# A change to a kernel

A Trainium2 kernel in Tile. Each change is traced through the code before it is run; then its result is given, and at the end why.

## The inputs

From the reference program:

~~~python
D_MODEL = 1024
BATCH = 1
SEQ = 1024
DEPTH = 1
NSA_HEADS = 8
NSA_KV_GROUPS = 2
NSA_HEAD_DIM = 64
CMP_LEN = 32
CMP_STRIDE = 16
CMP_HIDDEN = 128
SLC_LEN = 64
N_SELECT = 16
WINDOW = 512
Q_BLOCK = 128
FORCE_SCORE = 1e4
HGRN_HEADS = 4
HGRN_KEY_DIM = 128
HGRN_VAL_DIM = 128
HGRN_CHUNK = 64
D_FF = -(-8 * D_MODEL // (3 * 256)) * 256
RMS_EPS = 1e-6
NSA_WIDTH = NSA_HEADS * NSA_HEAD_DIM
NSA_KV_WIDTH = NSA_KV_GROUPS * NSA_HEAD_DIM
HGRN_KEY_WIDTH = HGRN_HEADS * HGRN_KEY_DIM
HGRN_VAL_WIDTH = HGRN_HEADS * HGRN_VAL_DIM
MIX_WIDTH = NSA_WIDTH + HGRN_VAL_WIDTH
IN_SIZES = (NSA_WIDTH,) + (NSA_KV_WIDTH,) * 6 + (3 * NSA_HEADS, HGRN_KEY_WIDTH, HGRN_KEY_WIDTH, HGRN_VAL_WIDTH, HGRN_VAL_WIDTH)
IN_WIDTH = sum(IN_SIZES)
kernel_name = 'nsa_hgrn2_hybrid_layer'
_drawn_inputs = setup_inputs
def setup_inputs(seed: int = 0) -> dict:
    key = jax.random.key(seed)
    k = jax.random.split(key, 17)
    f32 = jnp.float32
    dh = NSA_HEAD_DIM
    def nrm(kk, shape, scale):
        return jax.random.normal(kk, shape, f32) * scale
    return {
        'x': nrm(k[0], (BATCH, SEQ, D_MODEL), 1.0),
        'norm_mix': 1.0 + nrm(k[1], (DEPTH, D_MODEL), 0.02),
        'w_in': nrm(k[2], (DEPTH, D_MODEL, IN_WIDTH), D_MODEL ** -0.5),
        'q_norm': 1.0 + nrm(k[3], (DEPTH, dh), 0.02),
        'k_norm': 1.0 + nrm(k[4], (DEPTH, 3, dh), 0.02),
        'cmp_pos_k': nrm(k[5], (DEPTH, CMP_LEN, dh), 0.5),
        'cmp_pos_v': nrm(k[6], (DEPTH, CMP_LEN, dh), 0.5),
        'cmp_k_w1': nrm(k[7], (DEPTH, CMP_LEN * dh, CMP_HIDDEN), (CMP_LEN * dh) ** -0.5),
        'cmp_k_w2': nrm(k[8], (DEPTH, CMP_HIDDEN, dh), CMP_HIDDEN ** -0.5),
        'cmp_v_w1': nrm(k[9], (DEPTH, CMP_LEN * dh, CMP_HIDDEN), (CMP_LEN * dh) ** -0.5),
        'cmp_v_w2': nrm(k[10], (DEPTH, CMP_HIDDEN, dh), CMP_HIDDEN ** -0.5),
        'hgrn_lb_logits': nrm(k[11], (DEPTH + 1, HGRN_KEY_WIDTH), 0.5),
        'hgrn_o_norm': 1.0 + nrm(k[12], (DEPTH, HGRN_VAL_DIM), 0.02),
        'w_out': nrm(k[13], (DEPTH, MIX_WIDTH, D_MODEL), MIX_WIDTH ** -0.5),
        'norm_ffn': 1.0 + nrm(k[14], (DEPTH, D_MODEL), 0.02),
        'w_gate_up': nrm(k[15], (DEPTH, D_MODEL, 2 * D_FF), D_MODEL ** -0.5),
        'w_down': nrm(k[16], (DEPTH, D_FF, D_MODEL), D_FF ** -0.5),
    }
def setup_inputs(seed=0):
    import zlib
    import numpy as np
    out = dict(_drawn_inputs(seed))
    spreads = {}
    factors = {'norm_mix': 4.07,
     'q_norm': 8.0,
     'k_norm': 8.0,
     'cmp_pos_k': 2.792,
     'hgrn_o_norm': 7.136,
     'norm_ffn': 13.1,
     'cmp_pos_v': 4.645}
    for name, (base, spread) in spreads.items():
        noise = np.random.default_rng([zlib.crc32(name.encode()), seed]).standard_normal(out[name].shape)
        drawn = base * np.exp(spread * noise) if base else spread * noise
        out[name] = jnp.asarray(drawn.astype(out[name].dtype))
    for name, factor in factors.items():
        out[name] = (out[name] * factor).astype(out[name].dtype)
    return out
~~~

## The kernel

This version passes the check below. Parts that the changes do not touch are left out, as marked.

~~~python
from contextlib import ExitStack
import concourse.bass as bass
import concourse.tile as tile
from concourse import mybir
from concourse._compat import with_exitstack
from concourse.masks import make_identity
F32 = mybir.dt.float32
F32R = mybir.dt.float32r
BF16 = mybir.dt.bfloat16
I32 = mybir.dt.int32
U8 = mybir.dt.uint8
AF = mybir.ActivationFunctionType
OP = mybir.AluOpType
AX = mybir.AxisListType
PSUM = bass.MemoryType.PSUM
P = 128
D = 1024
T = 1024
NT = T // P
NK = D // P
DH = 64
HEADS = 8
GROUPS = 2
NCMP = 63
D_FF = 2816
NF = D_FF // P
EPS = 1e-6
FILL = 6.5
PRE = 4
EXTRA = 1
LATE = 4
KEEP = 2
C_Q, C_KC, C_VC, C_KS, C_VS, C_KW, C_VW, C_G, C_HQ, C_HF, C_HI, C_HG = (
    0, 512, 640, 768, 896, 1024, 1152, 1280, 1304, 1816, 2328, 2840)
@with_exitstack
def hybrid_layer(ctx: ExitStack, tc: tile.TileContext, x, x_t, par, w_in, k_norm, pos_k, pos_v,
                 ck_w1, ck_w2, cv_w1, cv_w2, w_out, norm_ffn, w_gu, w_down, cst, hmask, out):
    nc = tc.nc
    V, A, G, PE = nc.vector, nc.scalar, nc.gpsimd, nc.tensor
    const = ctx.enter_context(tc.tile_pool(name="const", bufs=1))
    small = ctx.enter_context(tc.tile_pool(name="small", bufs=2))
    big = ctx.enter_context(tc.tile_pool(name="big", bufs=1))
    wring = ctx.enter_context(tc.tile_pool(name="wring", bufs=8))
    raw = ctx.enter_context(tc.tile_pool(name="raw", bufs=3))
    ps = ctx.enter_context(tc.tile_pool(name="ps", bufs=1, space=PSUM))
    acc_n = [0]
    def acc():
        acc_n[0] ^= 1
        return ps.tile([P, 512], F32, name=f"a{acc_n[0]}", tag=f"a{acc_n[0]}", bufs=1)
    def ps_s():
        return ps.tile([P, 1024], F32, name="ps_s", tag="S", bufs=2)
    six = [0, None]
    def bank6():
        six[0] = (six[0] + 1) % 6
        if six[0] < 2:
            return acc()
        if six[0] % 2 == 0:
            six[1] = ps_s()
        return six[1][:, 512 * (six[0] % 2):512 * (six[0] % 2) + 512]
    def ps_t():
        return ps.tile([P, 512], F32, name="ps_t", tag="T", bufs=2)
    def wpages():
        return (raw.tile([P, 1024], F32, name="wraw", tag="r"), wring.tile([P, 1024], F32R, name="whi", tag="w"),
                wring.tile([P, 1024], F32R, name="wlo", tag="w"))
    def rpage():
        return raw.tile([P, 1024], F32, name="rpage", tag="r")
    def split(hi, lo, src, gain=None):
        if gain is None:
            A.activation(hi, src, AF.Copy)
            V.tensor_tensor(lo, src, hi.bitcast(F32), op=OP.subtract)
        else:
            A.activation(hi, src, AF.Copy, scale=gain)
            V.scalar_tensor_tensor(lo, src, gain, hi.bitcast(F32), op0=OP.mult, op1=OP.subtract)
    def mm3(o, ah, al, bh, bl, first, last):
        PE.matmul(o, ah, bh, start=first, stop=False)
        PE.matmul(o, ah, bl, start=False, stop=False)
        PE.matmul(o, al, bh, start=False, stop=last)
    def rsqrt(y, ss, n, scale, eps, parts=P):
        v = small.tile([P, 64], F32, name="rs_v", tag="rs_v")[:parts, :n]
        t = small.tile([P, 64], F32, name="rs_t", tag="rs_t")[:parts, :n]
        V.tensor_scalar(v, ss, scale, eps, op0=OP.mult, op1=OP.add)
        V.tensor_scalar(t.bitcast(I32), v.bitcast(I32), 1, None, op0=OP.logical_shift_right)
        V.tensor_scalar(y.bitcast(I32), t.bitcast(I32), -1, 0x5F3759DF, op0=OP.mult, op1=OP.add)
        for _ in range(3):
            V.tensor_tensor(t, y, y, op=OP.mult)
            V.scalar_tensor_tensor(t, t, -0.5, v, op0=OP.mult, op1=OP.mult)
            V.scalar_tensor_tensor(y, t, 1.5, y, op0=OP.add, op1=OP.mult)
    ident = const.tile([P, P], F32, name="ident")
    make_identity(nc, ident)
    identb = const.tile([P, P], BF16, name="identb")
    V.tensor_copy(identb, ident)
    par_t = const.tile([P, 18], F32, name="par_t")
    gains = const.tile([P, 24], F32, name="gains")
    lb_a = const.tile([P, 4], F32, name="lb_a")
    lb_b = const.tile([P, 4], F32, name="lb_b")
    gmx = par_t[:, 10:18]
    og = gains[:, 0:1]
    gq = gains[:, 1:2]
    hT_h = big.tile([P, NK, T], F32R, name="hT_h", tag="A1")
    hT_l = big.tile([P, NK, T], F32R, name="hT_l", tag="A2")
    kv1 = big.tile([P, NK, T], F32, name="kv1", tag="KV")
    rs_b = kv1[:, 7, :]
    vtok = kv1[:, 0:4, :].rearrange("p a (b e) -> p (a b) e", b=2)
    p12 = ExitStack()
    gpool = p12.enter_context(tc.tile_pool(name="gpool", bufs=1))
    cmask = gpool.tile([P, 1024], BF16, name="cmask")
    kc_st = gpool.tile([P, 256], F32R, name="kc_st")
    vc_st = gpool.tile([P, GROUPS, P], F32R, name="vc_st")
    vc_up = gpool.tile([P, GROUPS, P], F32R, name="vc_up")
    valid = gpool.tile([P, 1], F32, name="valid")
    kgain = gpool.tile([P, 3, DH], F32, name="kgain")
    gates = gpool.tile([P, NT, 24], F32, name="gates")
    rs_q = gpool.tile([P, 64], F32, name="rs_q")
    rsx = gpool.tile([P, NT], F32, name="rsx")
    rsh = gpool.tile([P, NT], F32, name="rsh")
    mixers = ExitStack()
    gmix = gpool.tile([P, 4, T], F32, name="gmix")
    qtok = gpool.tile([P, NT, 512], F32, name="qtok")
    xpool = mixers.enter_context(tc.tile_pool(name="xpool", bufs=1))
    hm = xpool.tile([P, 7, 2, 64], U8, name="hm")
    swap = xpool.tile([P, P], F32, name="swap")
    G.memset(swap, 0.0)
    G.affine_select(swap, swap, pattern=[[1, P]], compare_op=OP.not_equal, fill=1.0, base=1 - P, channel_multiplier=1)
    w_in3 = w_in[0].rearrange("(c p) n -> p c n", p=P)
    def in_load(cols, ncols, c0, c1):
        pages = [w[:, :(c1 - c0) * ncols].rearrange("p (c n) -> p c n", n=ncols) for w in wpages()]
        o = 0
        for s, w in cols:
            nc.sync.dma_start(pages[0][:, :, o:o + w], w_in3[:, c0:c1, s:s + w])
            o += w
        return c0, c1, *pages
    def in_split(loaded, ncols):
        parts = {}
        for c0, c1, r, hi, lo in loaded:
            split(hi, lo, r)
            for c in range(c0, c1):
                parts[c] = (hi[:, c - c0, :], lo[:, c - c0, :])
        return parts
    def in_units(cols, ncols, cuts=(0, 4, 8)):
        parts = {}
        for c0, c1 in zip(cuts, cuts[1:]):
            parts.update(in_split([in_load(cols, ncols, c0, c1)], ncols))
        return parts
    def tok_group(parts, ncols, evac, order=range(NT), bank=acc):
        for t in order:
            a = bank()
            for c in range(NK):
                wh, wl = parts[c]
                mm3(a[:, :ncols], hT_h[:, c, t * P:(t + 1) * P], hT_l[:, c, t * P:(t + 1) * P], wh, wl,
                    c == 0, c == NK - 1)
            evac(t, a)
    def tok_group4(parts, ncols, evac, order, bank):
        banks = [bank() for _ in order]
        for c0 in (0, 4):
            for a, t in zip(banks, order):
                for c in range(c0, c0 + 4):
                    wh, wl = parts[c]
                    mm3(a[:, :ncols], hT_h[:, c, t * P:(t + 1) * P], hT_l[:, c, t * P:(t + 1) * P], wh, wl,
                        c == 0, c == NK - 1)
                if c0:
                    evac(t, a)
    def dim_tile(parts, j, evac):
        for hf in range(2):
            a = acc()
            sl = slice(hf * 512, (hf + 1) * 512)
            for c in range(NK):
                wh, wl = parts[c]
                mm3(a, wh[:, j * P:(j + 1) * P], wl[:, j * P:(j + 1) * P], hT_h[:, c, sl], hT_l[:, c, sl],
                    c == 0, c == NK - 1)
            evac(hf, a)
    def norm_stats(src, junk):
        ss = small.tile([P, 1], F32, name="n_ss", tag="n_ss")
        rs = small.tile([P, 1], F32, name="n_rs", tag="n_rs", bufs=NT)
        A.activation(junk, src, AF.Square, accum_out=ss)
        rsqrt(rs, ss, 1, 1.0 / D, EPS)
        return rs
    with tc.tile_pool(name="p0", bufs=1) as p0:
        ones = p0.tile([P, 1], F32, name="ones")
        V.memset(ones, 1.0)
        ssx = p0.tile([P, NT], F32, name="ssx")
        nc.sync.dma_start(par_t, par)
        def x_stats(t):
            xn = p0.tile([P, D], F32, name="xn", tag="xn", bufs=2)
            nc.sync.dma_start(xn, x[0, t * P:(t + 1) * P, :])
            A.activation(xn, xn, AF.Square, accum_out=ssx[:, t:t + 1])
        six[0], six[1] = 1, None
        banks = [ps_t(), acc(), acc(), ps_t()] + [bank6() for _ in range(4)]
        for c in range(NK):
            xt = p0.tile([P, T], F32, name="xt", tag="xt", bufs=3)
            if c % 2 == 0:
                r, hi, lo = (w.rearrange("p (two n) -> p two n", two=2) for w in wpages())
            cuts = (0, 512, T) if c == 0 else (0, T)
            for a, b in zip(cuts, cuts[1:]):
                nc.sync.dma_start(xt[:, a:b], x_t[c * P:(c + 1) * P, a:b])
                if a == 0 and c < 2:
                    nc.sync.dma_start(r[:, c], w_in3[:, c, C_HI:C_HI + 512])
                elif a == 0 and c % 2 == 0:
                    nc.sync.dma_start(r, w_in3[:, c:c + 2, C_HI:C_HI + 512])
                split(hT_h[:, c, a:b], hT_l[:, c, a:b], xt[:, a:b], gmx[:, c:c + 1])
                if a == 0:
                    split(hi[:, c % 2], lo[:, c % 2], r[:, c % 2])
            for t in range(NT):
                mm3(banks[t], hT_h[:, c, t * P:(t + 1) * P], hT_l[:, c, t * P:(t + 1) * P], hi[:, c % 2], lo[:, c % 2],
                    c == 0, c == NK - 1)
                if c == NK - 1:
                    A.activation(vtok[:, t, :], banks[t], AF.Copy)
        for t in range(NT):
            x_stats(t)
        rsqrt(rsx, ssx, NT, 1.0 / D, EPS)
        V.tensor_scalar(rsh, rsx, 0.5, None, op0=OP.mult)
        for k in range(2):
            pt = ps_t()
            for t in range(4):
                PE.transpose(pt[:, t * P:(t + 1) * P], rsx[:, 4 * k + t:4 * k + t + 1].broadcast_to([P, P]), ident)
            A.activation(rs_b[:, 512 * k:512 * (k + 1)], pt, AF.Copy)
        for t in range(NT):
            G.tensor_scalar(vtok[:, t, :], vtok[:, t, :], rsx[:, t:t + 1], ones, op0=OP.mult, op1=OP.mult)
        c0 = p0.tile([P, 1024], F32, name="c0", tag="xn", bufs=2)
        nc.sync.dma_start(c0, cst[:, 0:1024])
        V.tensor_copy(cmask, c0)
        nc.sync.dma_start(valid, cst[:, 1024:1025])
        c1 = p0.tile([P, 1024], F32, name="c1", tag="xn", bufs=2)
        nc.sync.dma_start(c1[:, :896], hmask)
        V.tensor_copy(hm.rearrange("p l e n -> p (l e n)"), c1[:, :896])
        nc.sync.dma_start(kgain, k_norm.broadcast_to([P, 3, DH]))
        V.tensor_scalar(og, par_t[:, 8:9], 0.5, None, op0=OP.mult)
        V.tensor_scalar(gq, par_t[:, 9:10], 0.125, None, op0=OP.mult)
        l0, l1, mx, e, den = par_t[:, 0:4], par_t[:, 4:8], gains[:, 4:8], gains[:, 8:16], gains[:, 16:20]
        V.tensor_tensor(mx, l0, l1, op=OP.max)
# ... lines 230 to 236 left out
        V.tensor_scalar(lb_b, lb_b, 0.5, 0.5, op0=OP.mult, op1=OP.add)
    def across(first, dims):
        return bass.AP(tensor=first.tensor, offset=first.offset, ap=[list(first.ap[0])] + dims)
    def hgrn_head(h, hp, fp, qp, kp):
# ... lines 241 to 245 left out
        a3 = At.rearrange("p (c t) -> p c t", c=NT)
        V.tensor_tensor(a3, sd.rearrange("p (c t) -> p c t", c=NT),
                        ident[:, None, :].broadcast_to([P, NT, P]), op=OP.mult)
        V.tensor_tensor(qp, qp, fp, op=OP.mult)
# ... lines 250 to 273 left out
        tot = small.tile([P, NT], F32, name="tot", tag="tot")
# ... lines 275 to 293 left out
        ss = small.tile([P, NT], F32, name="o_ss", tag="o_ss")
        rs = small.tile([P, NT], F32, name="o_rs", tag="o_rs")
# ... lines 296 to 298 left out
        V.tensor_tensor(rs, rs, rsx, op=OP.mult)
# ... lines 300 to 306 left out
    def queries(k, order=range(NT), parts=None):
        def ev(t, a):
            A.activation(qtok[:, t, k * 256:(k + 1) * 256], a[:, :256], AF.Copy, scale=rsx[:, t:t + 1])
        parts = parts or in_units([(C_Q + 256 * k, 256)], 256)
        tok_group(parts, 256, ev, order)
        return parts
    with tc.tile_pool(name="hg", bufs=2) as hp:
        def gate_pair(h):
            gparts = in_units([(C_HG + h * P, 256)], 256)
            def ev_g(t, a):
                o = gmix[:, h:h + 2, t * P:(t + 1) * P]
                a3 = a[:, 0:256].rearrange("p (h n) -> p h n", h=2)
                A.activation(o, a3, AF.Tanh, scale=rsh[:, t:t + 1])
                V.scalar_tensor_tensor(o, o, 1.0, a3, op0=OP.add, op1=OP.mult)
            tok_group(gparts, 256, ev_g)
        def head(h):
            fp = hp.tile([P, T], F32, name="fp")
            qp = hp.tile([P, T], F32, name="qp")
            kp = hp.tile([P, T], F32, name="kp")
            parts = in_units([(C_HQ + h * P, P), (C_HF + h * P, P)], 256)
            def ev_q(hf, a):
                sl = slice(hf * 512, (hf + 1) * 512)
                V.tensor_tensor(qp[:, sl], a, rs_b[:, sl], op=OP.mult)
                A.activation(kp[:, sl], qp[:, sl], AF.Tanh, scale=0.5)
                V.scalar_tensor_tensor(qp[:, sl], kp[:, sl], 1.0, qp[:, sl], op0=OP.add, op1=OP.mult)
            def ev_f(hf, a):
                sl = slice(hf * 512, (hf + 1) * 512)
                V.tensor_tensor(fp[:, sl], a, rs_b[:, sl], op=OP.mult)
                A.activation(fp[:, sl], fp[:, sl], AF.Tanh, scale=0.5)
                V.tensor_scalar(kp[:, sl], fp[:, sl], -1.0, 1.0, op0=OP.mult, op1=OP.add)
                V.tensor_scalar(kp[:, sl], kp[:, sl], lb_a[:, h:h + 1], None, op0=OP.mult)
                V.tensor_scalar(fp[:, sl], fp[:, sl], lb_a[:, h:h + 1], lb_b[:, h:h + 1], op0=OP.mult, op1=OP.add)
            dim_tile(parts, 0, ev_q)
            dim_tile(parts, 1, ev_f)
            hgrn_head(h, hp, fp, qp, kp)
        gate_pair(0)
        head(0)
        head(1)
        gate_pair(2)
        head(2)
        head(3)
        def ev_c(t, a):
            A.activation(kcv[t // 4].rearrange("p (t n) -> p t n", n=256)[:, t % 4], a[:, 0:256], AF.Copy,
                         scale=rsx[:, t:t + 1])
        kcv = kv1[:, 4, :], kv1[:, 7, :]
        tok_group(in_units([(C_KC, 256)], 256), 256, ev_c)
        queries(0)
    dram = ctx.enter_context(tc.tile_pool(name="dram", bufs=1, space=bass.MemoryType.DRAM))
    x1_d = dram.tile([T, D], F32, name="x1_d")
    act_d = dram.tile([D_FF, T], F32, name="act_d")
    hq = [(t, n) for t in range(NT) for n in range(2)]
    def out_half(k0):
        parts = []
        for c in range(k0, k0 + 4):
            r, hi, lo = wpages()
            nc.sync.dma_start(r, w_out[0, c * P:(c + 1) * P, :])
            split(hi, lo, r)
            parts.append((hi, lo))
        return parts
    def out_tile(parts, t, n, mh, ml, bank):
        sl = slice(n * 512, (n + 1) * 512)
        a = bank()
        for c in range(4):
            wh, wl = parts[c]
            mm3(a, mh[:, c * P:(c + 1) * P], ml[:, c * P:(c + 1) * P], wh[:, sl], wl[:, sl], c == 0, c == 3)
        V.tensor_tensor(x1[:, t, sl], a, x1[:, t, sl], op=OP.add)
    def mixhl():
        return rpage().bitcast(F32R).rearrange("p (two n) -> p two n", two=2)
    def bank_f():
        return ps.tile([P, 512], F32, name="a1", tag="a1", bufs=1)
    mixed = {}
    def mix_parts(src):
        m = mixhl()
        mh, ml = (m[:, i].rearrange("p (c n) -> p c n", c=4) for i in range(2))
        V.tensor_copy(mh, src)
        V.tensor_tensor(ml, src, mh.bitcast(F32), op=OP.subtract)
        return m[:, 0], m[:, 1]
    def hgrn_out(t, n, bank=bank_f):
        if n == 0 and t:
            mixed[t] = mix_parts(gmix[:, :, t * P:(t + 1) * P])
        out_tile(w_b, t, n, *mixed[t], bank)
    with tc.tile_pool(name="cp", bufs=1) as cp:
        kcn = cp.tile([P, GROUPS, P], F32R, name="kcn")
# ... lines 390 to 393 left out
        def comp_gather(which):
            w1, w2, pos = ((ck_w1, ck_w2, pos_k), (cv_w1, cv_w2, pos_v))[which]
            w1t = cp.tile([P, 16, P], F32, name="w1t", tag="w1t")
            nc.sync.dma_start(w1t, w1[0].rearrange("(l p) n -> p l n", p=P))
            w2t = cp.tile([P, DH], F32, name="w2t", tag="w2t", bufs=2)
            nc.sync.dma_start(w2t, w2[0])
            post = cp.tile([16, P], F32, name="post", tag="post")
            nc.sync.dma_start(post, pos[0].rearrange("(l two) d -> l (two d)", two=2))
            kk = cp.tile([P, 16, P], F32, name="kk", tag="kk")
# ... lines 403 to 405 left out
            def ev(hf, a):
                for g in range(GROUPS):
                    for odd in range(2):
                        src = a[g * DH:(g + 1) * DH, :].rearrange("p (n l two) -> p two l n", l=8, two=2)[:, odd]
                        k3 = kk[odd * DH:(odd + 1) * DH, :, g * NCMP:(g + 1) * NCMP]
                        n0, n1 = 32 * hf, min(32 * hf + 32, NCMP)
                        A.activation(k3[:, 0:8, n0:n1], src[:, :, 0:n1 - n0], AF.Copy)
                        m0 = max(n0 - 1, 0)
                        V.tensor_copy(k3[:, 8:16, m0:32 * hf + 31], src[:, :, m0 + 1 - n0:32])
# ... lines 415 to 427 left out
        def comp_gelu(ph):
            bias = cp.tile([P, 1], F32, name="bias", tag="bias", bufs=2)
            V.tensor_copy(bias, ph[:, 126:127])
            u = cp.tile([P, 128], F32, name="u", tag="u", bufs=2)[:, 0:126]
            w = cp.tile([P, 128], F32, name="w", tag="w", bufs=2)[:, 0:126]
# ... lines 433 to 440 left out
        def comp_out(which, w, w2t):
# ... lines 442 to 445 left out
            if which == 0:
                n = cp.tile([P, GROUPS, DH], F32, name="n", tag="post")
# ... lines 448 to 450 left out
                ss = cp.tile([P, 2], F32, name="ss", tag="ss")
                rs = cp.tile([P, 2], F32, name="rs", tag="rs")
# ... lines 453 to 462 left out
        def comp_keys():
            pk = ps_t()
            for g in range(GROUPS):
                PE.transpose(pk[:, g * P:(g + 1) * P], kcn[:, g, :].bitcast(F32), ident)
            V.tensor_copy(kc_st[:, 0:128].rearrange("p (g n) -> p g n", g=GROUPS),
                          pk[:, 0:256].rearrange("p (g n) -> p g n", g=GROUPS)[:, :, 0:64])
# ... lines 469 to 476 left out
        kv2 = big.tile([P, NK, T], F32R, name="kv2", tag="KV")
        kst = {(b, g): kv2[:, 2 * b + g, :] for b in range(2) for g in range(GROUPS)}
        vst = [kv2[:, 4 + 2 * b:6 + 2 * b, :].rearrange("p a (t g e) -> p (a t) g e", t=4, g=GROUPS) for b in range(2)]
        ssq = small.tile([P, 64], F32, name="ssq", tag="ssq", bufs=1)
        for t in range(NT):
            jq = cp.tile([P, 512], F32, name="jq", tag="kraw", bufs=2)
# ... lines 483 to 485 left out
        def keys_out(b, hf, kd):
            for g in range(GROUPS):
                pt = ps_t()
                for t in range(4):
                    PE.transpose(pt[:, t * P:(t + 1) * P], kd[:, t, g, :].bitcast(F32), ident)
                A.activation(kst[b, g][:, hf * 512:(hf + 1) * 512], pt, AF.Copy)
        turned = None
        for b in (1, 0):
            ncols = (256, 280)[b]
            parts = in_units([((C_KS, C_KW)[b], ncols)], ncols, ((0, 4, 8), (0, 3, 6, 8))[b])
            for hf in range(2):
                kraw = cp.tile([P, 4, GROUPS, DH], F32, name="kraw", tag="kraw", bufs=2)
                kd = cp.tile([P, 4, GROUPS, P], F32R, name="kd", tag=("w1t", "kk")[hf])
                def ev(t, a, b=b, kraw=kraw):
                    a3 = a[:, 0:256].rearrange("p (k g d) -> p k g d", k=2, g=GROUPS)
                    r1 = rsx[:, t:t + 1]
                    A.activation(kraw[:, t % 4], a3[:, 0], AF.Copy, scale=r1)
                    vh = vst[b][:, t, :, 0:DH]
                    A.activation(vh, a3[:, 1], AF.Copy, scale=r1)
                    V.scalar_tensor_tensor(vst[b][:, t, :, DH:P], a3[:, 1], r1, vh.bitcast(F32), op0=OP.mult,
                                           op1=OP.subtract)
                    if b == 1:
                        A.activation(gates[:, t, :], a[:, 256:280], AF.Tanh, scale=rsh[:, t:t + 1])
# ... lines 509 to 513 left out
                if b == 0 and hf == 1:
                    x1 = big.tile([P, NT, D], F32, name="x1", tag="A1")
# ... lines 516 to 525 left out
                ss = small.tile([P, 8], F32, name="k_ss", tag="k_ss")
                rs = small.tile([P, 8], F32, name="k_rs", tag="k_rs")
# ... lines 528 to 537 left out
        V.tensor_scalar(gates, gates, 0.5, 0.5, op0=OP.mult, op1=OP.add)
    mixers.close()
    pbig = big.tile([P, 8, 1024], F32, name="pbig", tag="A2")
    pflat = pbig.rearrange("p a n -> p (a n)")
    with tc.tile_pool(name="at", bufs=1) as at:
        g_bc = at.tile([P, D], F32, name="g_bc")
# ... lines 544 to 561 left out
        def bank_t():
            return bank4s() if free[0] else ps_t()
        turns = [0, None]
        def bank4s():
            turns[0] = (turns[0] + 1) % 4
            if turns[0] < 2:
                return ps_t()
            if turns[0] == 2:
                turns[1] = ps_s()
            return turns[1][:, 512 * (turns[0] - 2):512 * (turns[0] - 1)]
        def bank_o():
            return ps.tile([P, 512], F32, name="a0", tag="a0", bufs=1)
        def segs(n):
            return [(0, n)] if n <= 512 else [(0, n // 2), (n // 2, n // 2)]
        def prep(qb):
# ... lines 577 to 580 left out
            for g in range(GROUPS):
# ... lines 582 to 584 left out
                q = at.tile([P, 2, 4, P], F32R, name="q", tag="q", bufs=3)
# ... lines 586 to 600 left out
            nm = small.tile([P, HEADS], F32, name="c_nm", tag="c_nm")
            den = small.tile([P, HEADS], F32, name="c_den", tag="c_den")
# ... lines 603 to 617 left out
        def score(qb, g, b, qs):
# ... lines 619 to 622 left out
            for r in range(4):
# ... lines 624 to 642 left out
                nm = small.tile([P, 1], F32, name="nm", tag="nm", bufs=4)
                den = small.tile([P, 1], F32, name="den", tag="den", bufs=4)
# ... lines 645 to 652 left out
        def values(qb, g, b, kb0, wts, o):
            for kb in range(kb0, qb + 1):
                pt = bank_t()
                i = kb - kb0 if b == 0 or qb < 4 else 0 if kb == kb0 else 1 if kb == qb else kb - kb0 + 1
                c0 = i * P
                for r in range(4):
                    PE.transpose(pt[:, r * P:(r + 1) * P], wts[r][:, c0:c0 + P], ident)
                ph = at.tile([P, 2, 512], F32R, name="ph", tag="ph", bufs=2)
                A.activation(ph[:, 0], pt, AF.Copy)
                V.tensor_tensor(ph[:, 1], pt, ph[:, 0].bitcast(F32), op=OP.subtract)
                PE.matmul(o, vst[b][:, kb, g, :], ph[:, 0], start=b == 0 and kb == kb0, stop=False)
                PE.matmul(o, vst[b][:, kb, g, :], ph[:, 1], start=False, stop=False)
        def finish(qb, g, pc3, o):
# ... lines 666 to 669 left out
            ph = at.tile([P, 2, 512], F32R, name="ph", tag="ph", bufs=2)
# ... lines 671 to 679 left out
            f = at.tile([P, 2, P], F32, name="fold", tag="fold")
# ... lines 681 to 690 left out
        w_t, load = None, 0
# ... lines 692 to 722 left out
    opA = big.tile([P, 2, 2, 4, 512], F32R, name="opA", tag="A2")
    opB = big.tile([P, 2, 2, 4, 512], F32R, name="opB", tag="KV")
    ff = ctx.enter_context(tc.tile_pool(name="ff", bufs=1))
    opC = ff.tile([P, 3, 2, 4, 512], F32R, name="opC", tag="opC")
    b11, b21, b22, t1o, t2o, t3o, t4o = (opA[:, 0], opA[:, 1], opB[:, 0], opB[:, 1], opC[:, 0], opC[:, 1], opC[:, 2])
    bank_i = [0]
    def bank4():
        bank_i[0] = (bank_i[0] + 1) % 4
        if bank_i[0] < 2:
            return ps_t()
        return acc()
    def operand(op, src, t):
        pt = bank4()
        for c in range(4):
            PE.transpose(pt[:, c * P:(c + 1) * P], src[:, c * P:(c + 1) * P], ident)
        pv = pt.rearrange("p (c n) -> p c n", c=4)
        hs = op[:, 0, :, t * P:(t + 1) * P]
        A.activation(hs, pv, AF.Copy)
        V.tensor_tensor(op[:, 1, :, t * P:(t + 1) * P], pv, hs.bitcast(F32), op=OP.subtract)
    w_gu3 = w_gu[0].rearrange("(c p) n -> p c n", p=P)
    ring = [4, None]
    def bank8():
        i = ring[0]
        ring[0] = (i + 1) % 8
        if i < 2:
            return acc()
        if i < 4:
            return ps_t()
        if i % 2 == 0:
            ring[1] = ps_s()
        return ring[1][:, 512 * (i % 2):512 * (i % 2) + 512]
    def product(src, op):
        o = bank8()
        w = wring.tile([P, 2, 512], F32R, name="wop", tag="w")
        split(w[:, 0], w[:, 1], src)
        for c in range(4):
            sl = slice(c * P, (c + 1) * P)
            mm3(o, w[:, 0, sl], w[:, 1, sl], op[:, 0, c], op[:, 1, c], c == 0, c == 3)
        return o
    def epage():
        return ff.tile([P, 512], F32, name="epage", tag="e", bufs=2)
    def gate_up_a(f):
        a = {}
        for j in range(2):
            r = rpage() if f * j != 1 else None
            for k in range(2):
                a[k, j] = r[:, 512 * k:512 * (k + 1)] if r is not None else epage()
                nc.sync.dma_start(a[k, j].rearrange("p (c n) -> p c n", c=4),
                                  w_gu3[:, 4 * j:4 * j + 4, k * D_FF + f * P:k * D_FF + (f + 1) * P])
        return a, product(a[0, 0], b11), product(a[0, 1], b21)
    def gate_up_sum(f, o1, o2):
        p1, c11 = (tmp[:, 4 * (f % 2) + i] for i in range(2))
        A.activation(p1, o1, AF.Copy)
        V.tensor_tensor(c11, o2, p1, op=OP.add)
    def gate_up_s1(f, a):
        s1 = tmp[:, 8 + f % 2] if f else ff.tile([P, 512], F32, name="s1", tag="d", bufs=5)
        G.tensor_tensor(s1, a[1, 0], a[1, 1], op=OP.add)
        G.tensor_tensor(a[1, 0], a[0, 0], a[1, 0], op=OP.subtract)
        return s1
    dif = {}
    def pair_a(t):
        operand(b22, x1[:, t + 4, 512:1024], t)
        if t == 3:
            V.tensor_tensor(x1[:, 7, 0:512], x1[:, 7, 0:512], x1[:, 3, 0:512], op=OP.subtract)
        operand(t1o, x1[:, t + 4, 0:512], t)
    def pair_d(t):
        xa, xb = x1[:, t, :], x1[:, t + 4, :]
        d = dif[t] = [ff.tile([P, 512], F32, name=f"d{i}", tag="d", bufs=5) for i in range(3)]
        (G if t < 3 else V).tensor_tensor(d[0], xb[:, 512:1024], xb[:, 0:512], op=OP.subtract)
        G.tensor_tensor(d[1], d[0], xa[:, 0:512], op=OP.subtract)
        G.tensor_tensor(d[2], xa[:, 512:1024], d[0], op=OP.subtract)
    def pair_b(t):
        for i, op in enumerate((t2o, t3o, t4o)):
            operand(op, dif[t][i], t)
# ... lines 797 to 809 left out
    tmp = big.tile([P, 16, 512], F32, name="tmp", tag="A1")
    def gate_up_b(f, a, s1):
        u2, c11, u3, c22 = (tmp[:, 4 * (f % 2) + i] for i in range(4))
        q = product(s1, t1o)
        G.tensor_tensor(s1, s1, a[0, 0], op=OP.subtract)
        V.tensor_tensor(u2, product(s1, t2o), u2, op=OP.add)
        G.tensor_tensor(a[0, 1], a[0, 1], s1, op=OP.subtract)
        V.tensor_tensor(u3, product(a[1, 0], t3o), u2, op=OP.add)
        V.tensor_tensor(c22, q, u3, op=OP.add)
        V.tensor_tensor(u2, q, u2, op=OP.add)
        V.tensor_tensor(u3, product(a[1, 1], t4o), u3, op=OP.add)
        V.tensor_tensor(u2, product(a[0, 1], b22), u2, op=OP.add)
        for hf, (gt, up) in enumerate(((c11, u3), (u2, c22))):
            th = ff.tile([P, 512], F32, name="th", tag="d", bufs=5)
# ... lines 824 to 836 left out
    NH = NF // 2
    act_a = big.tile([P, 16, 512], F32, name="act_a", tag="A2")
    act_b = big.tile([P, 16, 512], F32, name="act_b", tag="KV")
    act_c = ff.tile([P, 24, 512], F32, name="act_c", tag="opC")
    pages = ([act_a[:, i] for i in range(16)] + [act_b[:, i] for i in range(16)] + [act_c[:, i] for i in range(24)])
    a11, a12, a21, a22, tw = (pages[NH * i:NH * (i + 1)] for i in range(5))
    res = big.tile([P, 16, 512], F32, name="res", tag="A1")
    p1, v5, u4, c11 = (res[:, 4 * i:4 * i + 4] for i in range(4))
    def act_load(first, n, f, hf):
        tl, o = (act_a, first) if first < 16 else (act_b, first - 16) if first < 32 else (act_c, first - 32)
        nc.sync.dma_start(tl[:, o:o + n], act_d[f * P:(f + n) * P, hf * 512:(hf + 1) * 512].rearrange(
            "(i p) n -> p i n", p=P))
    act_plan = [(0, 2, 0, 0), (2, 2, 2, 0), (4, 3, 4, 0), (7, 4, 7, 0),
                (11, 3, 11, 0), (14, 2, 14, 0), (16, 3, 16, 0), (19, 3, 19, 0),
                (22, 4, 0, 1), (33, 3, 11, 1), (26, 3, 4, 1), (36, 4, 14, 1), (29, 3, 7, 1), (32, 1, 10, 1),
                (40, 4, 18, 1)]
    def w_pair(i, kh, nh):
        n = min(2, NH - i)
        r = rpage().rearrange("p (two n) -> p two n", two=2)
        f = kh * NH + i
        nc.sync.dma_start(r[:, :n], w_down[0, f * P:(f + n) * P, nh * 512:(nh + 1) * 512].rearrange(
            "(i p) n -> p i n", p=P))
        return [r[:, j] for j in range(n)]
    def parts_of(src):
        w = wring.tile([P, 2, 512], F32R, name="wop", tag="w")
        split(w[:, 0], w[:, 1], src)
        return w[:, 0], w[:, 1]
    def x_page(tok, nh, t):
        e = ff.tile([P, 512], F32, name="x_page", tag="d", bufs=5)
        row = (4 * tok + t) * P
        nc.sync.dma_start(e, x1_d[row:row + P, nh * 512:(nh + 1) * 512])
        return e
    def put(tok, nh, t, src):
        row = (4 * tok + t) * P
        nc.sync.dma_start(out[0, row:row + P, nh * 512:(nh + 1) * 512], src)
    def product4(acts, weights, done):
        o = [bank8() for _ in range(4)]
        last = []
        for i in range(NH):
            (ah, al), (wh, wl) = parts_of(acts(i)), parts_of(weights(i))
            last.append((ah, al, wh, wl))
            if i < NH - 2:
                for t in range(4):
                    mm3(o[t], ah[:, t * P:(t + 1) * P], al[:, t * P:(t + 1) * P], wh, wl, i == 0, False)
        for t in ((0, 2, 1, 3)):
            for i in range(NH - 2, NH):
                ah, al, wh, wl = last[i]
                mm3(o[t], ah[:, t * P:(t + 1) * P], al[:, t * P:(t + 1) * P], wh, wl, False, i == NH - 1)
            done(t, o[t])
    def loaded(kh, nh):
        cur = []
        def get(i):
            if i % 2 == 0:
                cur[:] = w_pair(i, kh, nh)
            return cur[i % 2]
        return get
    def plan(n):
        for _ in range(n):
            if act_plan:
                act_load(*act_plan.pop(0))
    plan(4)
    b11w, b12w, b21w, b22w = loaded(0, 0), loaded(0, 1), loaded(1, 0), loaded(1, 1)
    def acts1(i):
        if i >= 3 and i % 2:
            plan(1)
        return a11[i]
    def done1(t, o):
        A.activation(p1[:, t], o, AF.Copy)
        G.tensor_tensor(c11[:, t], p1[:, t], x_page(0, 0, t), op=OP.add)
    product4(acts1, b11w, done1)
    def acts2(i):
        plan(1)
        return a12[i]
    def done2(t, o):
        V.tensor_tensor(c11[:, t], o, c11[:, t], op=OP.add)
        put(0, 0, t, c11[:, t])
    product4(acts2, b21w, done2)
    def acts5(i):
        V.tensor_tensor(a21[i], a21[i], a22[i], op=OP.add)
        return a21[i]
    def weights5(i):
        b12 = b12w(i)
        G.tensor_tensor(tw[i], b12, b11w(i), op=OP.subtract)
        return tw[i]
    def done5(t, o):
        A.activation(v5[:, t], o, AF.Copy)
    product4(acts5, weights5, done5)
    def acts6(i):
        V.tensor_tensor(a21[i], a21[i], a11[i], op=OP.subtract)
        return a21[i]
    def weights6(i):
        G.tensor_tensor(tw[i], b22w(i), tw[i], op=OP.subtract)
        return tw[i]
    def done6(t, o):
        V.tensor_tensor(p1[:, t], o, p1[:, t], op=OP.add)
        G.tensor_tensor(u4[:, t], p1[:, t], v5[:, t], op=OP.add)
        G.tensor_tensor(u4[:, t], u4[:, t], x_page(0, 1, t), op=OP.add)
    product4(acts6, weights6, done6)
    def acts7(i):
        V.tensor_tensor(a11[i], a22[i], a21[i], op=OP.subtract)
        return a11[i]
    def weights7(i):
        b11 = b11w(i)
        G.tensor_tensor(b11, tw[i], b11, op=OP.subtract)
        return b11
    def done7(t, o):
        V.tensor_tensor(p1[:, t], o, p1[:, t], op=OP.add)
        G.tensor_tensor(v5[:, t], v5[:, t], p1[:, t], op=OP.add)
        G.tensor_tensor(v5[:, t], v5[:, t], x_page(1, 1, t), op=OP.add)
        put(1, 1, t, v5[:, t])
        G.tensor_tensor(p1[:, t], p1[:, t], x_page(1, 0, t), op=OP.add)
    product4(acts7, weights7, done7)
    def acts3(i):
        G.tensor_tensor(a12[i], a12[i], a21[i], op=OP.subtract)
        return a12[i]
    def done3(t, o):
        V.tensor_tensor(u4[:, t], o, u4[:, t], op=OP.add)
        put(0, 1, t, u4[:, t])
    product4(acts3, b22w, done3)
    def weights4(i):
        b21 = b21w(i)
        G.tensor_tensor(b21, tw[i], b21, op=OP.subtract)
        return b21
    def done4(t, o):
        V.tensor_tensor(p1[:, t], p1[:, t], o, op=OP.subtract)
        put(1, 0, t, p1[:, t])
    product4(lambda i: a22[i], weights4, done4)
def _order():
    import numpy as np
    o = np.arange(T).reshape(NT, P)
    o[1::2] = o[1::2, ::-1].copy()
    return o.reshape(T)
def _arrays(inputs):
    import numpy as np
    a = {n: np.asarray(v) for n, v in inputs.items()}
    x = a['x'][:, _order()]
    x_t = x[0].T
    par = np.concatenate([a['hgrn_lb_logits'].reshape(8, P).T, a['hgrn_o_norm'].reshape(1, P).T,
                          np.concatenate([a['q_norm'], a['q_norm']], axis=1).T, a['norm_mix'].reshape(NK, P).T], axis=1)
    cst, hm = _constants()
    rest = ['w_in', 'k_norm', 'cmp_pos_k', 'cmp_pos_v', 'cmp_k_w1', 'cmp_k_w2', 'cmp_v_w1', 'cmp_v_w2', 'w_out',
            'norm_ffn', 'w_gate_up', 'w_down']
    return [(n, np.ascontiguousarray(v)) for n, v in
            [('x', x), ('x_t', x_t), ('par', par)] + [(n, a[n]) for n in rest] + [('cst', cst), ('hmask', hm)]]
# ... lines 981 to 1000 left out
def kernel(**inputs):
# ... lines 1002 to 1007 left out
    for name, a in _arrays(inputs):
        arrays[f"in_{name}_dram"] = a
        args.append(nc.dram_tensor(f"in_{name}_dram", a.shape, _mybir.dt.from_np(a.dtype), kind="ExternalInput").ap())
    args.append(nc.dram_tensor("out_0_dram", (1, T, D), F32, kind="ExternalOutput").ap())
# ... lines 1012 to 1016 left out
~~~

## The check

Each version is built for the chip and then run in the instruction-level simulator with its race detector on. The run must end, and the outputs must be finite and agree with the reference within bounds. A version can fail by a data race, a semaphore race, a deadlock, NaN or inf, wrong values, a read of memory that it has not written, or a refusal by the build. The simulator fills memory that was never written with NaN and refuses most reads of bytes that still belong to an earlier tile. Tile gives a tile its slot at its first write; tiles of one tag take their slots in the order in which the code first writes them, while other ready work may be reordered; a deadlock over slots is found when the kernel is built.

## Change 1, to the kernel above

~~~diff
--- before.py
+++ after.py
@@ -168,6 +168,37 @@
                 mm3(a, wh[:, j * P:(j + 1) * P], wl[:, j * P:(j + 1) * P], hT_h[:, c, sl], hT_l[:, c, sl],
                     c == 0, c == NK - 1)
             evac(hf, a)
+    ring = [4, None]
+    def bank8():
+        i = ring[0]
+        ring[0] = (i + 1) % 8
+        if i < 2:
+            return acc()
+        if i < 4:
+            return ps_t()
+        if i % 2 == 0:
+            ring[1] = ps_s()
+        return ring[1][:, 512 * (i % 2):512 * (i % 2) + 512]
+    def parts_of(src):
+        w = wring.tile([P, 2, 512], F32R, name="wop", tag="w")
+        split(w[:, 0], w[:, 1], src)
+        return w[:, 0], w[:, 1]
+    def split_of(f):
+        return lambda i: parts_of(f(i))
+    def product4(n, acts, weights, done):
+        o = [bank8() for _ in range(4)]
+        last = []
+        for i in range(n):
+            (ah, al), (wh, wl) = acts(i), weights(i)
+            last.append((ah, al, wh, wl))
+            if i < n - 2:
+                for t in range(4):
+                    mm3(o[t], ah[:, t * P:(t + 1) * P], al[:, t * P:(t + 1) * P], wh, wl, i == 0, False)
+        for t in ((0, 2, 1, 3)):
+            for i in range(n - 2, n):
+                ah, al, wh, wl = last[i]
+                mm3(o[t], ah[:, t * P:(t + 1) * P], al[:, t * P:(t + 1) * P], wh, wl, i == 0, i == n - 1)
+            done(t, o[t])
     def norm_stats(src, junk):
         ss = small.tile([P, 1], F32, name="n_ss", tag="n_ss")
         rs = small.tile([P, 1], F32, name="n_rs", tag="n_rs", bufs=NT)
@@ -180,46 +211,125 @@
         ssx = p0.tile([P, NT], F32, name="ssx")
         nc.sync.dma_start(par_t, par)
         def x_stats(t):
-            xn = p0.tile([P, D], F32, name="xn", tag="xn", bufs=2)
+            xn = p0.tile([P, D], F32, name="xn", tag="xn", bufs=1)
             nc.sync.dma_start(xn, x[0, t * P:(t + 1) * P, :])
             A.activation(xn, xn, AF.Square, accum_out=ssx[:, t:t + 1])
-        six[0], six[1] = 1, None
-        banks = [ps_t(), acc(), acc(), ps_t()] + [bank6() for _ in range(4)]
-        for c in range(NK):
-            xt = p0.tile([P, T], F32, name="xt", tag="xt", bufs=3)
-            if c % 2 == 0:
-                r, hi, lo = (w.rearrange("p (two n) -> p two n", two=2) for w in wpages())
-            cuts = (0, 512, T) if c == 0 else (0, T)
-            for a, b in zip(cuts, cuts[1:]):
-                nc.sync.dma_start(xt[:, a:b], x_t[c * P:(c + 1) * P, a:b])
-                if a == 0 and c < 2:
-                    nc.sync.dma_start(r[:, c], w_in3[:, c, C_HI:C_HI + 512])
-                elif a == 0 and c % 2 == 0:
-                    nc.sync.dma_start(r, w_in3[:, c:c + 2, C_HI:C_HI + 512])
-                split(hT_h[:, c, a:b], hT_l[:, c, a:b], xt[:, a:b], gmx[:, c:c + 1])
-                if a == 0:
-                    split(hi[:, c % 2], lo[:, c % 2], r[:, c % 2])
-            for t in range(NT):
-                mm3(banks[t], hT_h[:, c, t * P:(t + 1) * P], hT_l[:, c, t * P:(t + 1) * P], hi[:, c % 2], lo[:, c % 2],
-                    c == 0, c == NK - 1)
-                if c == NK - 1:
-                    A.activation(vtok[:, t, :], banks[t], AF.Copy)
+        xs = [qtok[:, 2 * c:2 * c + 2, :].rearrange("p a n -> p (a n)") for c in range(4)] + [
+            kv1[:, c, :] for c in range(4, NK)]
+        def xb(half, c):
+            return xs[c][:, 512 * half:512 * (half + 1)]
+        def x_in(half, c):
+            sl = slice(512 * half, 512 * (half + 1))
+            nc.sync.dma_start(xb(half, c), x_t[c * P:(c + 1) * P, sl])
+            split(hT_h[:, c, sl], hT_l[:, c, sl], xb(half, c), gmx[:, c:c + 1])
+            G.tensor_scalar(xb(half, c), xb(half, c), gmx[:, c:c + 1], ones, op0=OP.mult, op1=OP.mult)
+        def x_parts(half, c):
+            return tuple(h[:, c, 512 * half:512 * (half + 1)] for h in (hT_h, hT_l))
+        def w_block(kh, nh, ahead=2):
+            cur = []
+            def get(i):
+                if i % 2 == 0:
+                    r = rpage().rearrange("p (two n) -> p two n", two=2)
+                    n0, c0 = (C_HI, C_HG)[nh], 4 * kh + i
+                    for c in range(0, 2, ahead):
+                        nc.sync.dma_start(r[:, c:c + ahead], w_in3[:, c0 + c:c0 + c + ahead, n0:n0 + 512])
+                    cur[:] = [r[:, 0], r[:, 1]]
+                return cur[i % 2]
+            return get
+        sums = p0.tile([P, 4, 512], F32, name="sums")
+        tw = p0.tile([P, 4, 512], F32, name="tw")
+        c11, c21 = ([vtok[:, 4 * k + t, :].rearrange("p (h n) -> p h n", h=4) for t in range(4)] for k in range(2))
+        c12, c22 = ([gmix[:, :, (4 * k + t) * P:(4 * k + t + 1) * P] for t in range(4)] for k in range(2))
+        def o4(o):
+            return o.rearrange("p (h n) -> p h n", h=4)
+        def spare():
+            return p0.tile([P, 512], F32, name="spare", tag="spare", bufs=2)
+        def acts(half, kh, load=True):
+            def get(i):
+                if load:
+                    x_in(half, 4 * kh + i)
+                return x_parts(half, 4 * kh + i)
+            return get
+        def done1(t, o):
+            A.activation(c21[t], o4(o), AF.Copy)
+        def done2(t, o):
+            V.tensor_tensor(c11[t], o4(o), c21[t], op=OP.add)
+        def acts5(i):
+            x_in(1, i)
+            x_in(1, 4 + i)
+            V.tensor_tensor(sums[:, i], xb(1, i), xb(1, 4 + i), op=OP.add)
+            return parts_of(sums[:, i])
+        b11w, b12w, b21w, b22w = w_block(0, 0), w_block(0, 1), w_block(1, 0), w_block(1, 1)
+        def weights5(i):
+            b12 = b12w(i)
+            G.tensor_tensor(tw[:, i], b12, b11w(i), op=OP.subtract)
+            return parts_of(tw[:, i])
+        def done5(t, o):
+            A.activation(c22[t], o4(o), AF.Copy)
+        def acts6(i):
+            V.tensor_tensor(sums[:, i], sums[:, i], xb(0, i), op=OP.subtract)
+            return parts_of(sums[:, i])
+        def weights6(i):
+            G.tensor_tensor(tw[:, i], b22w(i), tw[:, i], op=OP.subtract)
+            return parts_of(tw[:, i])
+        def done6(t, o):
+            V.tensor_tensor(c21[t], o4(o), c21[t], op=OP.add)
+            G.tensor_tensor(c12[t], c21[t], c22[t], op=OP.add)
+        def acts7(i):
+            d = spare()
+            V.tensor_tensor(d, xb(1, 4 + i), sums[:, i], op=OP.subtract)
+            return parts_of(d)
+        def weights7(i):
+            b11 = b11w(i)
+            G.tensor_tensor(b11, tw[:, i], b11, op=OP.subtract)
+            return parts_of(b11)
+        def gate(c, t):
+            th = spare()
+            A.activation(o4(th), c, AF.Tanh, scale=rsh[:, t:t + 1])
+            V.scalar_tensor_tensor(c, o4(th), 1.0, c, op0=OP.add, op1=OP.mult)
+        def done7(t, o):
+            V.tensor_tensor(c21[t], o4(o), c21[t], op=OP.add)
+            G.tensor_tensor(c22[t], c22[t], c21[t], op=OP.add)
+            gate(c22[t], 4 + t)
+        def acts3(i):
+            d = spare()
+            V.tensor_tensor(d, xb(0, 4 + i), sums[:, i], op=OP.subtract)
+            return parts_of(d)
+        def done3(t, o):
+            V.tensor_tensor(c12[t], o4(o), c12[t], op=OP.add)
+            gate(c12[t], t)
+        def weights4(i):
+            b21 = b21w(i)
+            G.tensor_tensor(b21, tw[:, i], b21, op=OP.subtract)
+            return parts_of(b21)
+        def v_scale(t):
+            G.tensor_scalar(vtok[:, t, :], vtok[:, t, :], rsx[:, t:t + 1], ones, op0=OP.mult, op1=OP.mult)
+        def done4(t, o):
+            V.tensor_tensor(c21[t], c21[t], o4(o), op=OP.subtract)
+            v_scale(4 + t)
+        product4(4, acts(0, 0), split_of(w_block(0, 0, 1)), done1)
+        product4(4, acts(0, 1), split_of(b21w), done2)
+        product4(4, acts5, weights5, done5)
         for t in range(NT):
             x_stats(t)
         rsqrt(rsx, ssx, NT, 1.0 / D, EPS)
         V.tensor_scalar(rsh, rsx, 0.5, None, op0=OP.mult)
+        product4(4, acts6, weights6, done6)
+        for t in range(4):
+            v_scale(t)
+        product4(4, acts7, weights7, done7)
+        product4(4, acts3, split_of(b22w), done3)
+        product4(4, acts(1, 1, False), weights4, done4)
         for k in range(2):
             pt = ps_t()
             for t in range(4):
                 PE.transpose(pt[:, t * P:(t + 1) * P], rsx[:, 4 * k + t:4 * k + t + 1].broadcast_to([P, P]), ident)
             A.activation(rs_b[:, 512 * k:512 * (k + 1)], pt, AF.Copy)
-        for t in range(NT):
-            G.tensor_scalar(vtok[:, t, :], vtok[:, t, :], rsx[:, t:t + 1], ones, op0=OP.mult, op1=OP.mult)
-        c0 = p0.tile([P, 1024], F32, name="c0", tag="xn", bufs=2)
+        c0 = p0.tile([P, 1024], F32, name="c0", tag="xn", bufs=1)
         nc.sync.dma_start(c0, cst[:, 0:1024])
         V.tensor_copy(cmask, c0)
         nc.sync.dma_start(valid, cst[:, 1024:1025])
-        c1 = p0.tile([P, 1024], F32, name="c1", tag="xn", bufs=2)
+        c1 = p0.tile([P, 1024], F32, name="c1", tag="xn", bufs=1)
         nc.sync.dma_start(c1[:, :896], hmask)
         V.tensor_copy(hm.rearrange("p l e n -> p (l e n)"), c1[:, :896])
         nc.sync.dma_start(kgain, k_norm.broadcast_to([P, 3, DH]))
@@ -311,14 +421,6 @@
         tok_group(parts, 256, ev, order)
         return parts
     with tc.tile_pool(name="hg", bufs=2) as hp:
-        def gate_pair(h):
-            gparts = in_units([(C_HG + h * P, 256)], 256)
-            def ev_g(t, a):
-                o = gmix[:, h:h + 2, t * P:(t + 1) * P]
-                a3 = a[:, 0:256].rearrange("p (h n) -> p h n", h=2)
-                A.activation(o, a3, AF.Tanh, scale=rsh[:, t:t + 1])
-                V.scalar_tensor_tensor(o, o, 1.0, a3, op0=OP.add, op1=OP.mult)
-            tok_group(gparts, 256, ev_g)
         def head(h):
             fp = hp.tile([P, T], F32, name="fp")
             qp = hp.tile([P, T], F32, name="qp")
@@ -339,10 +441,8 @@
             dim_tile(parts, 0, ev_q)
             dim_tile(parts, 1, ev_f)
             hgrn_head(h, hp, fp, qp, kp)
-        gate_pair(0)
         head(0)
         head(1)
-        gate_pair(2)
         head(2)
         head(3)
         def ev_c(t, a):
@@ -740,17 +840,6 @@
         A.activation(hs, pv, AF.Copy)
         V.tensor_tensor(op[:, 1, :, t * P:(t + 1) * P], pv, hs.bitcast(F32), op=OP.subtract)
     w_gu3 = w_gu[0].rearrange("(c p) n -> p c n", p=P)
-    ring = [4, None]
-    def bank8():
-        i = ring[0]
-        ring[0] = (i + 1) % 8
-        if i < 2:
-            return acc()
-        if i < 4:
-            return ps_t()
-        if i % 2 == 0:
-            ring[1] = ps_s()
-        return ring[1][:, 512 * (i % 2):512 * (i % 2) + 512]
     def product(src, op):
         o = bank8()
         w = wring.tile([P, 2, 512], F32R, name="wop", tag="w")
@@ -857,10 +946,6 @@
         nc.sync.dma_start(r[:, :n], w_down[0, f * P:(f + n) * P, nh * 512:(nh + 1) * 512].rearrange(
             "(i p) n -> p i n", p=P))
         return [r[:, j] for j in range(n)]
-    def parts_of(src):
-        w = wring.tile([P, 2, 512], F32R, name="wop", tag="w")
-        split(w[:, 0], w[:, 1], src)
-        return w[:, 0], w[:, 1]
     def x_page(tok, nh, t):
         e = ff.tile([P, 512], F32, name="x_page", tag="d", bufs=5)
         row = (4 * tok + t) * P
@@ -869,20 +954,6 @@
     def put(tok, nh, t, src):
         row = (4 * tok + t) * P
         nc.sync.dma_start(out[0, row:row + P, nh * 512:(nh + 1) * 512], src)
-    def product4(acts, weights, done):
-        o = [bank8() for _ in range(4)]
-        last = []
-        for i in range(NH):
-            (ah, al), (wh, wl) = parts_of(acts(i)), parts_of(weights(i))
-            last.append((ah, al, wh, wl))
-            if i < NH - 2:
-                for t in range(4):
-                    mm3(o[t], ah[:, t * P:(t + 1) * P], al[:, t * P:(t + 1) * P], wh, wl, i == 0, False)
-        for t in ((0, 2, 1, 3)):
-            for i in range(NH - 2, NH):
-                ah, al, wh, wl = last[i]
-                mm3(o[t], ah[:, t * P:(t + 1) * P], al[:, t * P:(t + 1) * P], wh, wl, False, i == NH - 1)
-            done(t, o[t])
     def loaded(kh, nh):
         cur = []
         def get(i):
@@ -903,14 +974,14 @@
     def done1(t, o):
         A.activation(p1[:, t], o, AF.Copy)
         G.tensor_tensor(c11[:, t], p1[:, t], x_page(0, 0, t), op=OP.add)
-    product4(acts1, b11w, done1)
+    product4(NH, split_of(acts1), split_of(b11w), done1)
     def acts2(i):
         plan(1)
         return a12[i]
     def done2(t, o):
         V.tensor_tensor(c11[:, t], o, c11[:, t], op=OP.add)
         put(0, 0, t, c11[:, t])
-    product4(acts2, b21w, done2)
+    product4(NH, split_of(acts2), split_of(b21w), done2)
     def acts5(i):
         V.tensor_tensor(a21[i], a21[i], a22[i], op=OP.add)
         return a21[i]
@@ -920,7 +991,7 @@
         return tw[i]
     def done5(t, o):
         A.activation(v5[:, t], o, AF.Copy)
-    product4(acts5, weights5, done5)
+    product4(NH, split_of(acts5), split_of(weights5), done5)
     def acts6(i):
         V.tensor_tensor(a21[i], a21[i], a11[i], op=OP.subtract)
         return a21[i]
@@ -931,7 +1002,7 @@
         V.tensor_tensor(p1[:, t], o, p1[:, t], op=OP.add)
         G.tensor_tensor(u4[:, t], p1[:, t], v5[:, t], op=OP.add)
         G.tensor_tensor(u4[:, t], u4[:, t], x_page(0, 1, t), op=OP.add)
-    product4(acts6, weights6, done6)
+    product4(NH, split_of(acts6), split_of(weights6), done6)
     def acts7(i):
         V.tensor_tensor(a11[i], a22[i], a21[i], op=OP.subtract)
         return a11[i]
@@ -945,14 +1016,14 @@
         G.tensor_tensor(v5[:, t], v5[:, t], x_page(1, 1, t), op=OP.add)
         put(1, 1, t, v5[:, t])
         G.tensor_tensor(p1[:, t], p1[:, t], x_page(1, 0, t), op=OP.add)
-    product4(acts7, weights7, done7)
+    product4(NH, split_of(acts7), split_of(weights7), done7)
     def acts3(i):
         G.tensor_tensor(a12[i], a12[i], a21[i], op=OP.subtract)
         return a12[i]
     def done3(t, o):
         V.tensor_tensor(u4[:, t], o, u4[:, t], op=OP.add)
         put(0, 1, t, u4[:, t])
-    product4(acts3, b22w, done3)
+    product4(NH, split_of(acts3), split_of(b22w), done3)
     def weights4(i):
         b21 = b21w(i)
         G.tensor_tensor(b21, tw[i], b21, op=OP.subtract)
@@ -960,7 +1031,7 @@
     def done4(t, o):
         V.tensor_tensor(p1[:, t], p1[:, t], o, op=OP.subtract)
         put(1, 0, t, p1[:, t])
-    product4(lambda i: a22[i], weights4, done4)
+    product4(NH, split_of(lambda i: a22[i]), split_of(weights4), done4)
 def _order():
     import numpy as np
     o = np.arange(T).reshape(NT, P)
~~~

### Trace

1. The diff in order.
   - `ring`, `bank8`, `parts_of` and `product4` move up to the helpers. `product4` gains `n`, `split_of` wraps its callables, and its tail uses `i == 0` as the start flag.
   - `xn` goes from two buffers to one. The `xt` tiles and the eight-bank loop go.
   - `xs` borrows `qtok` and `kv1[:, 4:8]`. `sums`, `tw` and `spare` are new in `p0`.
   - Seven half-size products fill `vtok` (HI columns) and `gmix` (HG columns).
   - `gate_pair` and its two calls go.
   - The later `ring = [4, None]`, `bank8`, `parts_of` and `product4` are deleted, and the seven later calls are rewritten.

2. The algebra. P1 = A11·B11 goes to c21, and `done2` gives c11 = P2 + P1. `acts5` is A21+A22, `weights5` is B12−B11, and P5 goes to c22. `acts6` subtracts A11 and `weights6` is B22−T1. `done6` gives c21 = P1+P6 and c12 = c21+P5. `acts7` is A22−S2 = A11−A21, and `weights7` is T2−B11 = B22−B12. `done7` makes c21 += P7 and c22 += c21. `acts3` is A12−S2 against B22, added to c12. `weights4` is T2−B21 against A22, subtracted from c21. These are the seven products with the right signs.

3. Is x scaled consistently? `x_in` splits `xb` with `gmx`, then `G.tensor_scalar` multiplies `xb` in place by `gmx`. The sums therefore use x·gain, as hT does. The in-place write follows the ScalarE and VectorE reads of the same bytes, an order Tile tracks. `ones` and `par_t` are written first.

4. Aliases. `xs[0..3]` covers all of `qtok` and `xs[4..7]` is `kv1[:, 4:8]`; `vtok` is `kv1[:, 0:4]`, so they are disjoint. `rs_b` is `kv1[:, 7]`, equal to `xs[7]`. It is written after the P4 product, while the last reader of `xb(.,7)` is `acts3` at i=3. P4 uses `x_parts` of hT. `queries` overwrites `qtok` only later. No stale read is visible.

5. Gate values. The removed code computed (tanh(rsh·a)+1)·a into `gmix[:, h:h+2, tokens]`. `gate` does the same over four heads from c12 or c22, after the `rsx`/`rsh` computation that precedes product 6. `v_scale` for t<4 follows that computation too, and for 4..7 it follows the subtraction in `done4`. Every `vtok` row is scaled once.

6. Engine rules. GpSimd operands are `xb`, `tw`, weight pages, the `vtok` rows, c12, c21 and c22, with `gmx`, `ones` and `rsx` as scalars, all SBUF; the Trainium skill's PSUM page bars GpSimd from PSUM, and none of these is PSUM. Each VectorE instruction has at most one PSUM input. Matmul operands are F32R with 128 columns stationary and 512 moving, one bank each.

7. Start flags. With n=4, i=0 starts in the main loop and the tail covers i=2 and 3, start False. With n=NH=11 the tail is 9 and 10. Each `bank8` result is a separate bank, halves of an S tile included, so no group clears another's bits.

8. Slots. One product with both sides split writes 8 `wring` tiles, exactly the ring, and the next product needs only earlier matmuls. `weights5` holds two `raw` pages of three, and the i=2 pages follow the i=0 page's last read. `spare` has two slots and each tile dies at its split or at the gate. `xn`, `c0` and `c1` chain through one slot.

9. Space. `p0` holds 32+32+8192+8192+4096+4096 = 24640 bytes. It lies on the same open pools as `cp`, whose printed tags are w1t 8192, kk 8192, kraw 4096, u and w 2048, kcn 1024, w2t 512, post 512, bias 64, ss and rs 64: 24704. `cp` fits in the passing version with `mixers` still open, so `p0` fits.

10. Names. Later definitions of `done1`, `tw`, `c11` and `b11w` rebind after the first phase has called its own. The later `product4` calls all pass `NH`.

11. What state does the hoisted `ring` carry to the feed-forward part? It starts at 4. Seven products draw 4 banks each, 28 in all, and (4+28) mod 8 = 0. The deleted second `ring = [4, None]` had made the first feed-forward `product` start at 4. No printed line sets it back.

12. Consequence. Formerly `gate_up_a(0)` took indices 4 and 5 and `gate_up_a(1)` took 6 and 7: both S tiles, which `operand` never uses, because `bank4` returns only `ps_t()` or `acc()`. Now `gate_up_a(0)` takes both `acc` banks (one buffer each) and `gate_up_a(1)` both T buffers: every bank that `bank4` can return.

13. When do those banks free? `gate_up_sum` reads o1 and o2 and writes into `tmp`, tag `A1`. That slot belongs to `x1` until its last reader. `x1` is read by `operand` in `pair_a`, through `bank4`, and by `pair_d`. Each `pair_d` takes three of the five `d` buffers, so `pair_d(1)`'s third tile needs `pair_b(0)`, which again goes through `bank4`.

14. The cycle: an `operand` written after `gate_up_a` waits for an `acc` or T slot, that slot waits for `gate_up_sum`, `gate_up_sum` waits for `tmp`'s slot, and that waits for `x1`'s readers, among them the `operand` or a `pair_d` behind it. Reordering does not help, since first writes of one tag keep code order.

15. Is `gate_up_a` written before those operands? The calling lines (797 to 809) are left out. The printed helpers point that way: `gate_up_s1` gives f=0 a `d` tile instead of `tmp`, and `gate_up_a` gives f=1, j=1 `epage`s because three `raw` pages are already held. Both show work begun before `tmp` can exist. If every `operand` came first, there would be no cycle.

16. `six` is another carried counter: it was 5 after the old loop and is now 0. Its next values are 1 (acc), then 2 and 3 (S), still a valid pairing. The remaining users of `bank6` are not printed.

17. Weighing. Values, aliases, space and engine rules hold in the new front part. The one serious finding is the ring phase: the early feed-forward products move from S onto the banks their own release depends on. The forecast is a slot deadlock found at build, with the unseen call order as the remaining doubt.

Verdict before the run: it deadlocks (chance of passing: 32 in 100).

### Result

The version deadlocked.

~~~text
DeadlockException: Deadlock detected!
Tile tmp_8047 (needed by I-8148, InstTensorTensor from kernel.py::868) is waiting for a slot of tag 'A1' of pool 'big' (bufs=1); all of that tag's slots are held by x1_3621.
Tile ps_t_8005 (needed by I-8006, InstMatmult from kernel.py::837) is waiting for a slot of tag 'T' of pool 'ps' (bufs=2); all of that tag's slots are held by ps_t_7970, ps_t_7986.
Tile rpage_8386 (needed by I-8387, InstDMACopy from kernel.py::859) is waiting for a slot of tag 'r' of pool 'raw' (bufs=3); all of that tag's slots are held by rpage_7963, rpage_8247, rpage_8250.
Tile a0_8026 (needed by I-8027, InstMatmult from kernel.py::837) is waiting for a slot of tag 'a0' (without tag= or offset=, a tile's tag is its name) of pool 'ps' (bufs=1); all of that tag's slots are held by a0_7931.
Tile a1_8033 (needed by I-8034, InstMatmult from kernel.py::837) is waiting for a slot of tag 'a1' (without tag= or offset=, a tile's tag is its name) of pool 'ps' (bufs=1); all of that tag's slots are held by a1_7947.
If the tiles on a line above must be live at the same time, raise bufs= for their tag or give some of them another tag.
  line 1083, in kernel: with _tile.TileContext(nc) as tc:
~~~

## Trying a fix

Steps 11 to 14 found it: the hoisted `ring` arrives at 0, so a0_7931, a1_7947, ps_t_7970 and ps_t_7986 hold `bank4`'s banks while tmp_8047 awaits x1_3621. The feed-forward phase must restart at 4; `six`, step 16's shifted counter, gets its former phase too.

~~~diff
--- before.py
+++ after.py
@@ -50,5 +50,5 @@
     def ps_s():
         return ps.tile([P, 1024], F32, name="ps_s", tag="S", bufs=2)
-    six = [0, None]
+    six = [5, None]
     def bank6():
         six[0] = (six[0] + 1) % 6
@@ -841,4 +841,5 @@
         V.tensor_tensor(op[:, 1, :, t * P:(t + 1) * P], pv, hs.bitcast(F32), op=OP.subtract)
     w_gu3 = w_gu[0].rearrange("(c p) n -> p c n", p=P)
+    ring[0] = 4
     def product(src, op):
         o = bank8()
~~~

With `ring[0]` at 4 the four early products take both S tiles again, and `operand` keeps the `acc` and T banks. `six` at 5 makes the next `bank6` return index 0, as in the passing version; the front part makes six `acc` calls and the removed gate pairs made 16, so that parity holds too. No tile or byte is added. The remaining risk is a fault in values or reads of the new front part that the build failure hid. Chance of passing: 88 in 100.

The patched version passed the check.

The run confirms that the build's deadlock is gone and that the outputs agree; the patched version was not run on a chip. `ring[0] = 4` cures the fault, adds no order beyond the passing kernel's banks and gives up no part of the change. No run tested `six = [5, None]` alone, so the need for it is not proven. Starting the hoisted ring at 0 would also bring it to 4 after 28 draws, untested.

## Why change 1 failed

The rule is that a bank must not be held until an event that itself waits for that bank. It comes from the pool: a tag's next tile gets a slot only after the last use of the tile that holds it.

In the passing kernel its one `ring = [4, None]`, set in the feed-forward part, kept the two sides apart. The first four feed-forward products sat in the two S tiles, and `bank4` returns nothing but `ps_t()` and `acc()`, so the transposes that `x1` needs before its slot can pass to `tmp` never waited for those products.

On a chip. The build stops while the instructions are being ordered, so no program exists and nothing reaches a chip.

The trace in hindsight. The forecast was right, and steps 11 to 14 decided it.

The counts hold on a recount: 28 draws, `p0` at 24640 bytes, `cp` at 24704, `six` at 5 before the change and 0 after it. The patched version puts both counters back.

Steps 13 and 15 leaned on the unprinted calls. The wait of `pair_d(1)` for `pair_b(0)` follows from the five `d` buffers if those calls come in that order, but the message lists no wait on tag `d`, so it is not part of the reported cycle. The doubt in step 15, whether `gate_up_a` precedes the operands, is settled: transposes do wait behind the products. Counting lines, the `tmp` write that the message names, at 868, is the one in `gate_up_s1`, not the `gate_up_sum` write that step 13 cited; both need the same slot.

The run of the patched version also shows that the products, aliases and space of the new front part hold under the check.

To carry over. When a bank-rotation helper is hoisted and shared with an earlier phase, count its calls modulo the ring length and check which banks the later phase then starts on, because a deleted re-initialisation may have been keeping them apart from another helper's banks.
